# A change to a kernel

A Trainium2 kernel in raw Bass. Each change is traced through the code before it is run; then its result is given, and at the end why.

## The inputs

From the reference program:

~~~python
D_MODEL = 1024
BATCH = 1
SEQ = 1024
DEPTH = 1
GRID_W = 64
N_MEM = 256
HEAD_DIM = 64
NA_HEADS = 8
NA_WIDTH = NA_HEADS * HEAD_DIM
NA_KH = 8
NA_KW = 16
RW_HEADS = 4
RW_WIDTH = RW_HEADS * HEAD_DIM
RW_LORA_W = 64
RW_LORA_A = 64
RW_LORA_G = 128
RW_PROJ = 3 * RW_WIDTH + 2 * RW_LORA_W + 2 * RW_LORA_A + RW_LORA_G
MEM_HEADS = 4
MEM_WIDTH = MEM_HEADS * HEAD_DIM
D_MIX = NA_WIDTH + RW_WIDTH + MEM_WIDTH
P_IN = 3 * NA_WIDTH + RW_PROJ + MEM_WIDTH
MOE_GROUPS = 4
MOE_EXPERTS_PER_GROUP = 4
MOE_EXPERTS = MOE_GROUPS * MOE_EXPERTS_PER_GROUP
MOE_TOP_K = 2
MOE_D_FF = 512
MOE_BLOCK = 128
RMS_EPS = 1e-6
RW_GN_EPS = 64e-5
kernel_name = 'hybrid_natten_rwkv7_hmoe_encoder'
~~~

The reference program's inputs, by name, type and shape:

~~~text
x: float32 [1, 1024, 1024]
mem: float32 [1, 256, 1024]
attn_norm_w: float32 [1, 1024]
w_in: float32 [1, 1024, 2944]
na_q_norm_w: float32 [1, 64]
na_k_norm_w: float32 [1, 64]
na_rpb: float32 [1, 8, 15, 31]
rw_mu_prev: float32 [1, 1152]
rw_mu_next: float32 [1, 1152]
rw_w0: float32 [1, 2, 256]
rw_w2: float32 [1, 2, 64, 256]
rw_a0: float32 [1, 2, 256]
rw_a2: float32 [1, 2, 64, 256]
rw_g2: float32 [1, 128, 256]
rw_k_k: float32 [1, 256]
rw_k_a: float32 [1, 256]
rw_r_k: float32 [1, 4, 64]
rw_ln_w: float32 [1, 256]
rw_ln_b: float32 [1, 256]
mem_norm_w: float32 [1, 1024]
w_mem_kv: float32 [1, 1024, 512]
mem_q_norm_w: float32 [1, 64]
mem_k_norm_w: float32 [1, 64]
w_out: float32 [1, 1024, 1024]
ffn_norm_w: float32 [1, 1024]
moe_w_group: float32 [1, 1024, 4]
moe_b_group: float32 [1, 4]
moe_w_expert: float32 [1, 1024, 16]
moe_b_expert: float32 [1, 16]
moe_w_gate: float32 [1, 16, 1024, 512]
moe_w_up: float32 [1, 16, 1024, 512]
moe_w_down: float32 [1, 16, 512, 1024]
~~~

## The kernel

This version passes the check below. Parts that the changes do not touch are left out, as marked.

~~~python
from contextlib import ExitStack
import math
import concourse.bass as bass
from concourse import mybir
F32 = mybir.dt.float32
I32 = mybir.dt.int32
ALU = mybir.AluOpType
ACT = mybir.ActivationFunctionType
AX = mybir.AxisListType
ds = bass.ds
P = 128
D = 1024
KD = D // P
SEQ = 1024
TT = SEQ // P
NMEM = 256
HD = 64
GRID_W = 64
ROWS = SEQ // GRID_W
KH, KW = 8, 16
NA_PAIRS = 4
RW_PAIRS = 2
MEM_PAIRS = 2
C_Q, C_K, C_V, C_RW, C_MQ, C_ALL = 0, 4, 8, 12, 21, 23
RWC = C_MQ - C_RW
CHUNK = 64
NCH = SEQ // CHUNK
# ... lines 28 to 43 left out
DECAY = math.exp(-0.5)
# ... lines 45 to 53 left out
CCOLS = dict(ident=128, pair_ones=128, ones=128, before=128, fold=64, eps=1, gn_eps=1,
# ... lines 55 to 65 left out
SIDE_Q = 8
NQ = GRID_W // SIDE_Q
LEFT, MID, RIGHT = 0, 1, 2
PITCH, PAD = 32, 8
KEY_WIDTH = [KW, KW + SIDE_Q - 1, KW]
def key_rows(R):
    first = window_start(SIDE_Q * R)
    return first, window_start(SIDE_Q * R + SIDE_Q - 1) + KH - first
def column_start(c):
    return min(max(c - KW // 2, 0), GRID_W - KW)
def key_columns(t):
    first = column_start(SIDE_Q * t)
    return first, column_start(SIDE_Q * t + SIDE_Q - 1) + KW - first
def kind(t):
    return LEFT if t == 0 else RIGHT if t == NQ - 1 else MID
def key_count(v, R):
    return key_rows(R)[1] * key_columns((0, 1, NQ - 1)[v])[1]
COLUMN_ORDER = [0, NQ - 1, *range(1, NQ - 1)]
V_TILES = [(t, R, a) for t in COLUMN_ORDER for R in range(2) for a in range(-(-key_count(kind(t), R) // P))]
# ... lines 85 to 91 stand in the diff
    return i if d == 0 else NCH - 1 - i
def bias_background(pool, s, filled):
    neg = s.inp["neg_fill"].rearrange("c d k -> c (d k)")
    n = 0
    for v in (LEFT, MID, RIGHT):
        e = 2 if v == MID else 4
        for R in range(2):
            flat = s.bias_dram[v, R].rearrange("h q n -> (h q) n").rearrange("(b a e) n -> b a (e n)", a=HALF_P, e=e)
            for b in range(8 // e):
                pool.dma_start(flat[b], neg[:, 0:flat.shape[2]]).then_inc(filled, 16)
                n += 16
    flat = s.bias_columns[MID].rearrange("(a e) k -> a (e k)", e=15)
    pool.dma_start(flat, neg[:, 0:flat.shape[1]]).then_inc(filled, 16)
    return n + 16
def bias_columns(eng, s, v, placed):
    rpb = s.inp["na_rpb"]
    H = 2 * NA_PAIRS
    width, at, skip, run = (KEY_WIDTH[v], 0, KW // 2 - 1, KW) if v == MID else (PITCH, 1, SIDE_Q if v == LEFT else 0, KW + SIDE_Q - 1)
    t = s.bias_columns[MID] if v == MID else s.bias_wide[v]
    dst = bass.AP(t.tensor, at, [[15 * H * width + 1, SIDE_Q], [width, 15 * H], [1, run]])
    src = bass.AP(rpb.tensor, skip, [[0, SIDE_Q], [31, 15 * H], [1, run]])
    eng.dma_start(dst, src).then_inc(placed, 16)
def bias_rows(eng, s, r, placed):
# ... lines 115 to 117 left out
    H = 2 * NA_PAIRS
    for v in (LEFT, MID, RIGHT):
        width = KEY_WIDTH[v]
        n = count * width
        dst = bass.AP(s.bias_dram[v, R].tensor, r % SIDE_Q * SIDE_Q * n + (start - first) * width, [[HALF_P * n, H], [n, SIDE_Q], [1, KH * width]])
        src = bass.AP(s.bias_columns[v].tensor, (start - r + KH - 1) * width, [[15 * width, H], [15 * H * width, SIDE_Q], [1, KH * width]])
        eng.dma_start(dst, src).then_inc(placed, 16)
ORDER = [S_LW, S_K, S_K + 1, S_LA, S_R, S_R + 1, S_LG, S_V, S_V + 1, *range(C_Q, C_Q + 4), *range(C_K, C_K + 4),
# ... lines 126 to 134 left out
SEQUENCE = [(d, p) for p in range(RW_PAIRS) for d in range(2)]
def projection(nc, s):
    with ExitStack() as c:
# ... lines 138 to 142 left out
        unit = [sb(f"unit{d}", [P, NCH, 4, CHUNK]) for d in range(2)]
# ... lines 144 to 146 left out
        ps = c.enter_context(nc.psum_tensor("pj_ps", [P, 2, 2, 512], F32))
        ps_n = c.enter_context(nc.psum_tensor("pj_ps_n", [P, SEQ], F32))
        ps_g = c.enter_context(nc.psum_tensor("pj_ps_g", [P, 2, 512], F32))
# ... lines 150 to 153 left out
        squared, sum_ready, std_ready, normed, own = (sem(n) for n in ("squared", "sum", "std", "normed", "own"))
# ... lines 155 to 157 left out
        cum_ready, exped, exped_part, scaled, kd_ready, bonus_ready, b_ready, unit_ready = (
            sem(n) for n in ("cum", "exped", "exped_part", "scaled", "kd", "bonus", "b", "unit_ready"))
# ... lines 160 to 162 left out
        row_sum, row_std, row_inv, row_normed, row_turned, row_stored = (
            sem("row_" + n) for n in ("sum", "std", "inv", "normed", "turned", "stored"))
# ... lines 165 to 169 left out
        dt = s.mixT[:, 3, :].rearrange("p (g j) -> p g j", j=SIDE)
        w2, a2, g2 = (s.proj[:, 2, n * 256:(n + 1) * 256] for n in range(3))
        kk_sq = [s.proj[:, S_V + p, :] for p in range(RW_PAIRS)]
# ... lines 173 to 175 left out
        cum = [s.proj[:, C_MQ + d, :] for d in range(2)]
        vt = s.proj[:, S_K:S_K + 2, :].rearrange("p n (c v) -> p n c v", v=HD)
# ... lines 178 to 180 left out
        def square(ap):
            return ap.rearrange("p (i j) -> p i j", j=SIDE)
# ... lines 183 to 199 left out
        def chunks(ap):
            return ap.rearrange("p (c t) -> p c t", t=CHUNK)
# ... lines 202 to 211 left out
        def _(pool):
            pool.wait_ge(row_normed, NORM_TILES)
            assert bias_background(pool, s, bias_filled) == BIAS_FILLS
            for p in range(RW_PAIRS):
                pool.wait_ge(kk_ready, p + 1)
                for d in range(2):
# ... lines 218 to 221 left out
                    pool.tensor_tensor(unit[d][:, :, 2, :], chunks(kk(p)), chunks(a[d]), ALU.mult).then_inc(b_ready, 1)
                for d in range(2):
# ... lines 224 to 227 left out
                    for f in (2, 3):
                        pool.tensor_tensor(unit[d][:, :, f, :], unit[d][:, :, f, :], chunks(cum[d]), ALU.mult).then_inc(unit_ready, 1)
                    pool.wait_ge(unit_ready, 2 * j + 2)
                    pool.wait_ge(scaled, 2 * j + 2)
                    pool.dma_start(s.p_dram[2 * d + p].rearrange("c p k -> p c k"), unit[d][:, :, :, :].rearrange("p c f t -> p c (f t)"))\
# ... lines 233 to 236 left out
        def _(sp):
            def through_dram(p, dst):
                sp.wait_ge(a_out, 8 * (p + 1))
                sp.dma_start(bass.AP(s.a_dram.tensor, p * P * SIDE * SIDE, [[SIDE, P], [4 * SIDE * SIDE, 32], [1, SIDE]]), dt).then_inc(a_stored, 16)
# ... lines 241 to 244 left out
            def store_inverses(p):
                sp.wait_ge(finished, p + 1)
                for d, src in enumerate((ti[p], am[p])):
                    sp.dma_start(s.t_dram[p, d * 64:(d + 1) * 64], src[d * 64:(d + 1) * 64, :, :].rearrange("p i j -> p (i j)")).then_inc(t_stored, 16)
# ... lines 249 to 259 left out
            for t, col in enumerate(ORDER[:PLAIN_TILES]):
# ... lines 261 to 297 left out
        def _(pe):
# ... lines 299 to 304 left out
            def lora(lhsT, rhs):
                begin()
                for half in range(2):
                    mm = pe.matmul(ps_g[:, half, :], lhsT, rhs[:, half * 512:(half + 1) * 512], start=True, stop=True)
# ... lines 309 to 311 left out
            def lora_pair(w, rhs, p):
# ... lines 313 to 315 left out
                for half in range(2):
                    for d, dst in enumerate((ps_g[:, half, :], ps_n[:, half * 512:(half + 1) * 512])):
                        mm = pe.matmul(dst, w[d * HD:(d + 1) * HD, p * P:(p + 1) * P], rhs[d * HD:(d + 1) * HD, half * 512:(half + 1) * 512], start=True, stop=True)
                        if half:
# ... lines 320 to 323 left out
            def couplings(d, p):
# ... lines 325 to 329 left out
                for ch in range(NCH):
                    q0, q1 = ch % 2 * CHUNK, (ch % 2 + 1) * CHUNK
                    for h in range(2):
                        p0, p1 = h * HD, (h + 1) * HD
                        mm = pe.matmul(ps_g[q0:q1, h, ch // 2 * CHUNK:(ch // 2 + 1) * CHUNK], unit[d][p0:p1, ch, left, :], unit[d][p0:p1, ch, right, :],
                                       start=True, stop=True)
                mm.then_inc(round_done, 1)
            def turn_values(p, part):
                begin()
                for k in range(8):
                    tok = slice((part * 8 + k) * CHUNK, (part * 8 + k + 1) * CHUNK)
                    for h in range(2):
                        p0, p1 = h * HD, (h + 1) * HD
                        mm = pe.matmul(ps_g[p0:p1, h, k * HD:(k + 1) * HD], s.proj[p0:p1, S_V + p, tok], s.ident[p0:p1, p0:p1], start=True, stop=True)
# ... lines 344 to 353 left out
            def memory_keys(j):
                for k in range(KD):
                    mm = pe.matmul(ps[:, 1, 0, j * NMEM:(j + 1) * NMEM], kv_w[:, k, j * P:(j + 1) * P], memT[:, k, :], start=(k == 0), stop=(k == KD - 1))
                mm.then_inc(kv_done, 1)
            def memory_values(m):
                for k in range(KD):
                    mm = pe.matmul(ps[:, 1, 1, m * 256:(m + 1) * 256], memT[:, k, m * P:(m + 1) * P], kv_w[:, k, 256:512], start=(k == 0), stop=(k == KD - 1))
# ... lines 361 to 383 left out
            for t, half in [(0, 0), (1, 0), (0, 1), (1, 1), *((t, half) for t in range(2, C_ALL) for half in range(2))]:
                if half == 0:
# ... lines 386 to 395 left out
                if t < 2:
                    pe.wait_ge(row_stored, NORM_TILES if half else HALF_READY)
                    if t == 1:
                        pe.wait_ge(values_out if half else keys_out, 2)
                for n in range(KD):
                    if (t, half, n) in between:
                        turn_rows(MEM_TILES + between[t, half, n])
                    if t < PLAIN_TILES:
                        mm = pe.matmul(ps[:, t % 2, half, :], w_tile(t)[:, n, :], s.hT[:, n, half * 512:(half + 1) * 512],
                                       start=(n == 0), stop=(n == KD - 1))
                    else:
                        b = 2 * (t - PLAIN_TILES) + half
                        mm = pe.matmul(ps[:, t % 2, half, :], s.hT[:, n, b * P:(b + 1) * P], w_v[:, n, :], start=(n == 0), stop=(n == KD - 1))
                mm.then_inc(done, 1)
                if half == 0 and t >= 2 and item(t) is not None:
                    item_sums(t)
                now = 2 * t + half + 1
# ... lines 413 to 437 left out
                    turn_values(0, now - 21)
                if now in (34, 35):
                    couplings(now - 34, 1)
                if now in (37, 38):
                    turn_values(1, now - 37)
        @block.scalar
        def _(act):
            def decay(d, p):
                act.wait_ge(round_done, (7 if p else 1) + d)
                src = ps_n[:, :].rearrange("p (a n) -> p a n", a=2) if d and p else ps_g[:, :, :]
                act.activation(lw[d].rearrange("p (a n) -> p a n", a=2), src, ACT.Sigmoid, bias=s.par("w0", 4)[:, 2 * d + p:2 * d + p + 1])\
                    .then_inc(taken, 1)
            def rate(d, p):
                act.wait_ge(round_done, (9 if p else 5) + d)
                src = ps_n[:, :].rearrange("p (a n) -> p a n", a=2) if d else ps_g[:, :, :]
                act.activation(a[d].rearrange("p (a n) -> p a n", a=2), src, ACT.Sigmoid, bias=s.par("a0", 4)[:, 2 * d + p:2 * d + p + 1])\
                    .then_inc(taken, 1)
            def exponents(d, p):
                n = 2 * d + p
                act.wait_ge(cum_ready, 2 * p + d + 1)
                incl = lw[d] if d else cum[d]
                act.activation(unit[d][:, :, 0, :], unit[d][:, :, 0, :], ACT.Exp, scale=-DECAY)
                act.activation(unit[d][:, :, 1, :], chunks(incl), ACT.Exp, scale=-DECAY)
                act.activation(s.ec[:, n, :], chunks(cum[d])[:, :, CHUNK - 1], ACT.Exp, scale=-DECAY).then_inc(exped_part, 1)
                act.wait_ge(exped_part, 2 * p + d + 1)
                act.activation(cum[d], incl, ACT.Exp, scale=DECAY).then_inc(exped, 1)
            def key_square(p):
                act.wait_ge(kk_scaled, p + 1)
                act.activation(kk_sq[p], kk(p), ACT.Square).then_inc(kk_squared, 1)
            def key_root(p):
                act.wait_ge(round_done, 3 + p)
                act.activation(kk_sq[p].rearrange("p (a n) -> p a n", a=2), ps_g[:, :, :], ACT.Sqrt).then_inc(taken, 1)
            def gate(p):
                act.wait_ge(round_done, 13 + p)
                act.activation(s.mixT[:, 4 + p, :].rearrange("p (a n) -> p a n", a=2), ps_g[:, :, :], ACT.Copy).then_inc(taken, 1)
            def values(p, part):
                act.wait_ge(round_done, (19 if p else 15) + part)
                for h in range(2):
                    p0, p1 = h * HD, (h + 1) * HD
                    o = act.activation(vt[p0:p1, p, part * 8:(part + 1) * 8, :].rearrange("p c v -> p (c v)"), ps_g[p0:p1, h, :], ACT.Copy)
                o.then_inc(taken, 1)
            for n in range(NORM_TILES):
# ... lines 480 to 487 left out
                act.activation(row_st[:, n, 1:2], row_st[:, n, 0:1], ACT.Sqrt, bias=s.eps, scale=1.0 / D).then_inc(row_std, 1)
            act.wait_ge(kv_done, 4)
            for m in range(2):
                act.activation(s.mv[:, m, :], ps[:, 1, 1, m * 256:(m + 1) * 256], ACT.Copy).then_inc(values_out, 1)
            for t, col in enumerate(ORDER):
# ... lines 493 to 512 left out
                if item(t) is not None:
# ... lines 514 to 518 left out
                    last = act.activation(std[:, 0:512], ps_n[:, 0:512], ACT.Sqrt, bias=s.eps, scale=1.0 / HD)
                    if ln > 512:
                        for h in range(2):
                            o, p0 = (1 - h) * HD, h * HD
                            last = act.activation(std[p0:p0 + HD, 512:], ps_n[o:o + HD, 512:], ACT.Sqrt, bias=s.eps[p0:p0 + HD, :], scale=1.0 / HD)
# ... lines 524 to 539 left out
                both = ps[:, t % 2, :, :].rearrange("p a b -> p (a b)")
                if t < RW_TILES:
                    act.wait_ge(prepared, 1)
                    act.activation(s.proj[:, col, :], both, ACT.Copy, scale=keep[:, col - C_RW:col - C_RW + 1]).then_inc(out0, 1)
                else:
# ... lines 545 to 549 left out
                    if col < C_K:
                        for R in range(2):
                            o = act.activation(s.proj[:, col, R * 512:(R + 1) * 512].rearrange("p (t r c) -> p r t c", r=SIDE_Q, c=SIDE_Q),
                                               ps[:, t % 2, R, :].rearrange("p (r t c) -> p r t c", r=SIDE_Q, c=SIDE_Q), ACT.Copy)
# ... lines 554 to 578 left out
        def _(dve):
# ... lines 580 to 585 left out
            def shifted(t):
                n = ORDER[t] - C_RW
                src, dst = ps[:, t % 2, :, :].rearrange("p a b -> p (a b)"), s.proj[:, ORDER[t], :]
                dve.wait_ge(out0, t + 1)
                then(dve.scalar_tensor_tensor(out=dst[:, 1:], in0=src[:, :-1], scalar=s.par("mu_p", RWC)[:, n:n + 1], in1=dst[:, 1:],
                                              op0=ALU.mult, op1=ALU.add))
                dve.scalar_tensor_tensor(out=dst[:, :-1], in0=src[:, 1:], scalar=s.par("mu_n", RWC)[:, n:n + 1], in1=dst[:, :-1],
# ... lines 593 to 607 left out
            def cumulate(d, p):
# ... lines 609 to 612 left out
                then(dve.tensor_tensor_scan(cum[d], go, lw[d], 0.0, ALU.mult, ALU.add))
                if d == 0:
                    dve.tensor_tensor(unit[d][:, :, 0, :], chunks(cum[d]), chunks(lw[d]), ALU.subtract).then_inc(cum_ready, 1)
                else:
                    total = chunks(cum[d])[:, :, CHUNK - 1:CHUNK].to_broadcast([P, NCH, CHUNK])
                    then(dve.tensor_tensor(unit[d][:, :, 0, :], total, chunks(cum[d]), ALU.subtract))
                    dve.tensor_tensor(chunks(lw[d]), unit[d][:, :, 0, :], chunks(lw[d]), ALU.add).then_inc(cum_ready, 1)
            def scale_products(d, p):
# ... lines 621 to 623 left out
                dve.tensor_tensor(unit[d][:, :, 0, :], unit[d][:, :, 0, :], chunks(kk(p)), ALU.mult).then_inc(scaled, 1)
                dve.tensor_tensor(unit[d][:, :, 1, :], unit[d][:, :, 1, :], chunks(s.proj[:, S_R + p, :]), ALU.mult).then_inc(scaled, 1)
            def update_key(d, p):
                dve.wait_ge(taken, (9 if p else 5) + d)
                then(dve.tensor_scalar(unit[d][:, :, 3, :], chunks(a[d]), 1.0, s.par("k_a", 2)[:, p:p + 1], ALU.subtract, ALU.mult))
                dve.scalar_tensor_tensor(out=unit[d][:, :, 3, :], in0=unit[d][:, :, 3, :], scalar=1.0, in1=chunks(s.proj[:, S_K + p, :]),
                                         op0=ALU.add, op1=ALU.mult).then_inc(kd_ready, 1)
            def sum_keys(p):
                dve.wait_ge(kd_ready, 2 * p + 2)
                dve.wait_ge(scaled, 4 * p + 4)
                then(dve.tensor_tensor(chunks(key_sum[p]), unit[0][:, :, 3, :], unit[1][:, :, 3, :], ALU.add))
                dve.scalar_tensor_tensor(out=s.proj[:, S_R + p, :], in0=key_sum[p], scalar=s.par("r_k", 2)[:, p:p + 1],
                                         in1=s.proj[:, S_R + p, :], op0=ALU.mult, op1=ALU.mult).then_inc(bonus_ready, 1)
            def mask(d, p):
# ... lines 638 to 640 left out
                for q in range(4):
                    p0, p1 = q * SIDE, (q + 1) * SIDE
                    out = dt[p0:p1, d * 16:(d + 1) * 16, :].rearrange("p (h k) j -> p h k j", h=2)
                    src = ps_g[p0:p1, :, :].rearrange("p h (k c) -> p h k c", c=CHUNK)[:, :, :, q % 2 * SIDE:(q % 2 + 1) * SIDE]
                    below = s.below[p0:p1, :].unsqueeze(1).unsqueeze(1).to_broadcast([SIDE, 2, 8, SIDE])
                    dve.tensor_tensor(out, src, below, ALU.mult).then_inc(a_out, 1)
                dve.wait_ge(a_out, 8 * p + 4 * d + 4)
                dve.sem_inc(taken, 1)
            def identity(p):
# ... lines 650 to 654 left out
                then(dve.memset(flat[:, 0:SIDE * SIDE:SIDE + 1], 1.0))
# ... lines 656 to 675 left out
            for n in range(1, NORM_TILES):
                norm_rows(n)
                store_rows(n - 1)
                if n == MEM_TILES + 3:
                    dve.wait_ge(kv_done, 2)
                    for j in range(2):
                        dve.tensor_copy(s.mkT[:, j, :], ps[:, 1, 0, j * NMEM:(j + 1) * NMEM]).then_inc(keys_out, 1)
            store_rows(NORM_TILES - 1)
            dve.tensor_copy(s.key_rows[:, :], s.keys)
            for n, name in enumerate(("naq_w", "mq_w")):
# ... lines 686 to 690 left out
            then(dve.memset(chunks(go)[:, :, 0:1], 0.0))
# ... lines 692 to 749 left out
HALF_P = P // 2
BASE = [0, 2 * HALF_P]
def attention(nc, s):
    with ExitStack() as c:
# ... lines 754 to 759 left out
        tables = [sb(f"table{v}", [P, NA_PAIRS, sum(key_count(v, R) for R in range(2))]) for v in range(3)]
# ... lines 761 to 792 left out
        def values(i):
            return [n for n, (t, R, a) in enumerate(V_TILES) if t == COLUMN_ORDER[i]]
        def landed(i):
            return 16 * sum(len(values(m)) for m in range(i % V_SLOTS, i + 1, V_SLOTS))
        @block.sync
        def _(sp):
# ... lines 799 to 804 left out
            for v in (LEFT, RIGHT, MID):
                at = 0
                for R in range(2):
                    keys = key_count(v, R)
                    src = s.bias_dram[v, R].rearrange("(j a) q n -> a q j n", a=2)
                    for h in range(2):
# ... lines 811 to 813 left out
                        sp.dma_start(tables[v][p0:p0 + HALF_P, :, at:at + keys], src[h]).then_inc(table_in[v], 16)
                    at += keys
        @block.gpsimd
        def _(pool):
            pool.memset(s.ring[:, :, :, :], 0.0).then_inc(s.ring_zeroed, 1)
# ... lines 819 to 822 left out
            for i, t in enumerate(COLUMN_ORDER):
                for m, n in enumerate(values(i)):
# ... lines 825 to 829 left out
                    pool.indirect_dma_start(out=vring[i % V_SLOTS * 5 + m][0:rows, :], out_offset=None, in_=s.v_dram,
                                            in_offset=bass.IndirectOffsetOnAxis(ap=s.key_rows[0:rows, n:n + 1], axis=0)).then_inc(s.v_in[i % V_SLOTS], 16)
        @block.tensor
        def _(pe):
            def scores(k):
# ... lines 835 to 837 left out
                for R in range(2):
                    n = keys_of(k, R)
                    r0, nr = key_rows(R)
                    c0, width = key_columns(t)
                    for h in range(2):
                        p0, p1 = h * HALF_P, (h + 1) * HALF_P
                        o0 = slot(R, h) * HALF_P
                        q = s.proj[p0:p1, (C_MQ if mem else C_Q) + j, (R * NQ + t) * HALF_P:(R * NQ + t + 1) * HALF_P]
                        if mem:
                            mm = pe.matmul(ps_s[o0:o0 + HALF_P, k % 2, R, 0:n], q, s.mkT[p0:p1, j, :], start=True, stop=True)
                        else:
                            grid = s.proj[p0:p1, C_K + j, :].rearrange("p (r c) -> p r c", c=GRID_W)
                            mm = pe.matmul(ps_s[o0:o0 + HALF_P, k % 2, R, 0:n].rearrange("p (r c) -> p r c", c=width), q,
                                           grid[:, r0:r0 + nr, c0:c0 + width], start=True, stop=True)
                mm.then_inc(scored, 1)
            def turn(k):
# ... lines 854 to 856 left out
                for R in range(2):
                    for a in range(pieces(k, R)):
                        o0 = a % 2 * HALF_P
                        for b in range(2):
                            p0, p1 = b * HALF_P, (b + 1) * HALF_P
                            mm = pe.matmul(ps_t[o0:o0 + HALF_P, b, BASE[R] + a // 2 * HALF_P:BASE[R] + (a // 2 + 1) * HALF_P],
                                           pr(k, R)[p0:p1, k % 3, a * HALF_P:(a + 1) * HALF_P], diag[p0:p1, k % 2, R, :], start=True, stop=True)
# ... lines 864 to 895 left out
        def _(dve):
# ... lines 897 to 914 left out
            def scale(k):
# ... lines 916 to 920 left out
                dve.tensor_tensor(diag[:, k % 2, :, :], s.fold.unsqueeze(1).to_broadcast([P, 2, HALF_P]),
# ... lines 922 to 931 left out
            for x in range(N + 4):
                if x < N:
                    bias(x)
                if 1 <= x <= N:
                    scale(x - 1)
                if x >= 4:
                    store(x - 4)
        @block.scalar
        def _(act):
            for x in range(N + 2):
                if x < N:
                    for R in range(2):
                        act.wait_ge(biased, 2 * x + R + 1)
                        if x >= 3 and R == 0:
                            act.wait_ge(turned, x - 2)
                        n = keys_of(x, R)
                        act.activation(pr(x, R)[:, x % 3, 0:n], ssb[R][:, x % 2, 0:n], ACT.Exp, bias=nm[:, x % 2, R:R + 1], scale=-1.0,
                                       accum_out=rs[:, x % 3, R:R + 1]).then_inc(exped, 1)
                if x >= 2:
                    k = x - 2
                    act.wait_ge(turned, k + 1)
                    if k >= 2:
# ... lines 954 to 969 stand in the diff
    with ExitStack() as c:
        def sb(name, shape):
            return c.enter_context(nc.sbuf_tensor("sc_" + name, shape, F32))
        def sem(name):
            return c.enter_context(nc.semaphore("sc_" + name))
        vt = s.proj[:, S_K:S_K + 2, :].rearrange("p n (c v) -> p n c v", v=HD)
        yb = s.proj[:, 0:2, :].rearrange("p n t -> p (n t)").rearrange("p (c n v) -> p c n v", n=RW_PAIRS, v=HD)
        room = s.wd[0].rearrange("p k n -> p (k n)")
        lm = room[:, 0:12 * NU * HD].rearrange("p (b n f v) -> p b n f v", b=2, n=NU, f=6)
        room = s.wd[1].rearrange("p k n -> p (k n)")
# ... lines 980 to 985 stand in the diff
        W, FIRST, LOW, U, Y, STATE = (HD * n for n in range(6))
        prods, masked, pre_scaled = (sem(n) for n in ("products", "masked", "pre_scaled"))
        w_sum, w_out, first_sum, first_out, low_sum, low_out, u_sum, u_out, y_sum, y_out, s_out = (
            sem(n) for n in ("w_sum", "w_out", "first_sum", "first_out", "low_sum", "low_out", "u_sum", "u_out", "y_sum", "y_out", "s_out"))
        y_summed, y_centred, y_squared, y_spread, y_rooted, y_inverted, y_scaled = (
            sem("y_" + n) for n in ("summed", "centred", "squared", "spread", "rooted", "inverted", "scaled"))
        def final_y(i):
            return yb[:, NCH - 1 - i:i + 1:2 * i + 1 - NCH, :, :]
        nc.all_engine_barrier()
        block = c.enter_context(nc.Block())
        @block.sync
        def _(sp):
            def load_piece(n):
                k, half = n // 2, slice(n % 2 * 512, n % 2 * 512 + 512)
                if k < KD:
                    sp.dma_start(s.w_out[:, k, half], s.inp["w_out"][k * P:(k + 1) * P, half]).then_inc(s.w_out_in, 16)
                else:
                    t = k - KD
                    sp.dma_start(s.x1[:, t, half], s.inp["x"][t * P:(t + 1) * P, half]).then_inc(s.x1_in[t // 2], 16)
            def load_pieces(i):
                load_piece(2 * (i - 2))
                if i >= 3:
                    sp.wait_ge(low_sum, NU * (i - 1))
                load_piece(2 * (i - 2) + 1)
            for i in range(2, NCH):
# ... lines 1011 to 1016 stand in the diff
                load_pieces(i)
            for i in range(NCH, NCH + 2):
                sp.wait_ge(y_sum, NU * (i - 2))
# ... lines 1020 to 1081 stand in the diff
                    for m, right in enumerate((wu[:, n, 3, :], vt[:, p, ch, :])):
                        for p0, p1 in HEADS:
                            pe.matmul(ps[p0:p1, n, 1, STATE:STATE + HD], lm[p0:p1, b, n, 4 + m, :], right[p0:p1, :], start=(m == 0), stop=(m == 1))
                    for m, (left, right) in enumerate(((f[:, n, 1, :], st[:, n, :]), (lm[:, b, n, 1, :], wu[:, n, 3, :]), (lm[:, b, n, 3, :], vt[:, p, ch, :]))):
                        for p0, p1 in HEADS:
                            mm = pe.matmul(ps[p0:p1, n, 1, Y:Y + HD], left[p0:p1, :], right[p0:p1, :], start=(m == 0), stop=(m == 2))
                    mm.then_inc(y_sum, 1)
        @block.vector
        def _(dve):
            def mask(i, n):
                at = i * NU + n
                dve.wait_ge(prods, at + 1)
                if i >= 2:
                    dve.wait_ge(y_sum, at - 2 * NU + 1)
                dve.tensor_tensor(lm[:, i % 2, n, :, :].rearrange("p f c -> p (f c)"), ps[:, n, 0, 0:6 * HD], s.l_mask[UNITS[n][0]], ALU.mult).then_inc(masked, 1)
            def centre(i):
                at = i - FINAL + 1
                dve.wait_ge(y_out, NU * (i + 1))
# ... lines 1100 to 1103 left out
                for side, ch in enumerate((NCH - 1 - i, i)):
                    dve.scalar_tensor_tensor(out=yb[:, ch], in0=moment[:, i % 3, MEAN, side].unsqueeze(2).to_broadcast([P, RW_PAIRS, HD]), scalar=-1.0 / HD,
                                             in1=yb[:, ch], op0=ALU.mult, op1=ALU.add).then_inc(y_centred, 1)
# ... lines 1107 to 1112 left out
            def scale(i):
# ... lines 1114 to 1120 left out
                dve.tensor_tensor(final_y(i), final_y(i), moment[:, i % 3, RATE].unsqueeze(3).to_broadcast([P, 2, RW_PAIRS, HD]), ALU.mult).then_inc(y_scaled, 1)
            def statistics(i):
                if i - 3 >= FINAL:
                    scale(i - 3)
                if FINAL <= i - 2 < NCH:
                    spread(i - 2)
                if FINAL <= i - 1 < NCH:
                    centre(i - 1)
            dve.memset(st[:, :, :], 0.0).then_inc(s_out, NU)
            for n in range(NU):
                mask(0, n)
            for i in range(NCH):
                statistics(i)
                if i + 1 < NCH:
                    mask(i + 1, 0)
                    mask(i + 1, 1)
                for n in range(NU):
                    at = i * NU + n
                    dve.wait_ge(low_sum, at + 1)
                    dve.tensor_tensor(wu[:, n, 2, :], ps[:, n, 1, LOW:LOW + HD], wu[:, n, 0, :], ALU.add).then_inc(low_out, 1)
                if i + 1 < NCH:
                    mask(i + 1, 2)
                    mask(i + 1, 3)
                for n, (d, p) in enumerate(UNITS):
                    at, ch = i * NU + n, step_chunk(i, d)
                    dve.wait_ge(y_sum, at + 1)
                    dve.wait_ge(pre_scaled, at + 1)
                    dve.scalar_tensor_tensor(out=st[:, n, :], in0=ps[:, n, 1, STATE:STATE + HD], scalar=s.ec[:, n, ch:ch + 1], in1=stp[:, n, :],
                                             op0=ALU.mult, op1=ALU.add).then_inc(s_out, 1)
                    if i < NCH // 2:
                        dve.tensor_copy(yb[:, ch, p, :], ps[:, n, 1, Y:Y + HD]).then_inc(y_out, 1)
                    else:
                        dve.tensor_tensor(yb[:, ch, p, :], ps[:, n, 1, Y:Y + HD], yb[:, ch, p, :], ALU.add).then_inc(y_out, 1)
        @block.scalar
        def _(act):
# ... lines 1156 to 1161 left out
            def root(i):
# ... lines 1163 to 1166 left out
                act.activation(moment[:, i % 3, ROOT], moment[:, i % 3, VAR], ACT.Sqrt, bias=s.gn_eps, scale=1.0 / HD).then_inc(y_rooted, 1)
            def statistics(i):
                if FINAL <= i - 2 < NCH:
                    root(i - 2)
                if FINAL <= i - 1 < NCH:
                    square(i - 1)
            for i in range(NCH):
                for n, (d, p) in enumerate(UNITS):
                    act.wait_ge(s_out, i * NU + n + 1)
                    act.activation(stp[:, n, :], st[:, n, :], ACT.Copy, scale=s.ec[:, n, step_chunk(i, d):step_chunk(i, d) + 1]).then_inc(pre_scaled, 1)
                    act.wait_ge(w_sum, i * NU + n + 1)
                    act.activation(wu[:, n, 0, :], ps[:, n, 1, W:W + HD], ACT.Copy).then_inc(w_out, 1)
                for n in range(NU):
                    act.wait_ge(first_sum, i * NU + n + 1)
                    act.activation(wu[:, n, 1, :], ps[:, n, 1, FIRST:FIRST + HD], ACT.Copy, scale=-1.0).then_inc(first_out, 1)
                for n in range(NU):
                    act.wait_ge(u_sum, i * NU + n + 1)
                    act.activation(wu[:, n, 3, :], ps[:, n, 1, U:U + HD], ACT.Copy, scale=-1.0).then_inc(u_out, 1)
                statistics(i)
MEAN, VAR, ROOT, RATE = range(4)
FINAL = NCH // 2
ATTENTION, RWKV = (0, 1, 2, 3, 6, 7), (4, 5)
EARLY = 2
def out_products(pe, s, t, half, chunks):
    for k in chunks:
        mm = pe.matmul(s.ps_out[:, t % 2, half * 512:(half + 1) * 512], s.mixT[:, k, t * P:(t + 1) * P],
                       s.w_out[:, k, half * 512:(half + 1) * 512], start=(k == ATTENTION[0]), stop=(k == RWKV[-1]))
    return mm
def rwkv_out(nc, s):
    with ExitStack() as c:
# ... lines 1197 to 1199 left out
        pair_ps = [c.enter_context(nc.psum_tensor(f"ro_ps{p}", [P, SEQ], F32)) for p in range(RW_PAIRS)]
# ... lines 1201 to 1203 left out
        LAST = NCH - 1
        def final_y(i):
            return yb[:, NCH - 1 - i:i + 1:2 * i + 1 - NCH, :, :]
        block = c.enter_context(nc.Block())
        yb = s.proj[:, 0:2, :].rearrange("p n t -> p (n t)").rearrange("p (c n v) -> p c n v", n=RW_PAIRS, v=HD)
        @block.tensor
        def _(pe):
            def turn(p):
                for i in range(NCH):
                    for p0, p1 in HEADS:
                        mm = pe.matmul(pair_ps[p][p0:p1, i * CHUNK:(i + 1) * CHUNK], yb[p0:p1, i, p, :], s.fold[p0:p1, :], start=True, stop=True)
                mm.then_inc(turned, 1)
            def bonus_sums(p):
                pe.wait_ge(stored, p + 1)
                for half in range(2):
                    mm = pe.matmul(pair_ps[p][:, half * 512:(half + 1) * 512], s.pair_ones, s.proj[:, S_BONUS[p], half * 512:(half + 1) * 512], start=True, stop=True)
# ... lines 1220 to 1223 left out
            for p in range(RW_PAIRS):
# ... lines 1225 to 1231 left out
        def _(act):
            act.wait_ge(centred, 2)
            act.activation(s.sq[:, LAST % 2], final_y(LAST), ACT.Square).then_inc(squared, 1)
            for n, i in enumerate((LAST - 1, LAST)):
                act.wait_ge(spread, n + 1)
                act.activation(s.moment[:, i % 3, ROOT], s.moment[:, i % 3, VAR], ACT.Sqrt, bias=s.gn_eps, scale=1.0 / HD).then_inc(rooted, 1)
            for p in range(RW_PAIRS):
                act.wait_ge(turned, p + 1)
                act.activation(yt[:, p, :], pair_ps[p][:, :], ACT.Identity, scale=s.par("ln_w", 2)[:, p:p + 1], bias=s.par("ln_b", 2)[:, p:p + 1]).then_inc(stored, 1)
        @block.vector
        def _(dve):
            def scale(i, count):
                dve.reciprocal(s.moment[:, i % 3, RATE], s.moment[:, i % 3, ROOT]).then_inc(inverted, 1)
                dve.wait_ge(inverted, count)
                dve.tensor_tensor(final_y(i), final_y(i), s.moment[:, i % 3, RATE].unsqueeze(3).to_broadcast([P, 2, RW_PAIRS, HD]), ALU.mult).then_inc(scaled, 1)
            dve.tensor_reduce(s.moment[:, LAST % 3, MEAN], final_y(LAST), AX.X, ALU.add).then_inc(summed, 1)
            dve.wait_ge(summed, 1)
            for side, ch in enumerate((0, LAST)):
                dve.scalar_tensor_tensor(out=yb[:, ch], in0=s.moment[:, LAST % 3, MEAN, side].unsqueeze(2).to_broadcast([P, RW_PAIRS, HD]), scalar=-1.0 / HD,
                                         in1=yb[:, ch], op0=ALU.mult, op1=ALU.add).then_inc(centred, 1)
            dve.tensor_reduce(s.moment[:, (LAST - 1) % 3, VAR], s.sq[:, (LAST - 1) % 2], AX.X, ALU.add).then_inc(spread, 1)
            scale(LAST - 2, 1)
# ... lines 1254 to 1256 left out
            scale(LAST - 1, 2)
            dve.wait_ge(rooted, 2)
            dve.wait_ge(centred, 2)
            scale(LAST, 3)
            for p in range(RW_PAIRS):
# ... lines 1262 to 1274 left out
def out_projection_router(nc, s):
    with ExitStack() as c:
# ... lines 1277 to 1285 left out
        st = sb("st", [P, 2, 4])
# ... lines 1287 to 1341 left out
        def _(pool):
            pool.wait_ge(cleared, 16)
            pool.wait_ge(tok_ready, 1)
            for g in range(PAIRS):
                pool.wait_ge(placed, g + 1)
                for t in (2 * g, 2 * g + 1):
                    for k in range(2):
                        pool.indirect_dma_start(out=s.tok_dram, out_offset=bass.IndirectOffsetOnAxis(ap=slot[:, k, t:t + 1], axis=0),
# ... lines 1350 to 1354 left out
        def _(pe):
# ... lines 1356 to 1360 left out
            for t in range(TT + 2):
                if t < TT:
                    if t >= 2:
                        pe.wait_ge(added, 2 * (t - 1))
                    for half in range(2):
                        out_products(pe, s, t, half, RWKV if t < EARLY else ATTENTION + RWKV).then_inc(done, 1)
# ... lines 1367 to 1388 left out
        def _(dve):
# ... lines 1390 to 1404 left out
            def choose(g):
                two = slice(2 * g, 2 * g + 2)
                gl, el, oh = lg[:, two, 0:NG], lg[:, two, NG:], s.oh[:, :, two, :]
# ... lines 1408 to 1422 left out
                link(dve.tensor_reduce(s.chosen[:, :, two], t16[:, :, :, :], AX.X, ALU.add))
            def weigh(g):
                two = slice(2 * g, 2 * g + 2)
# ... lines 1426 to 1434 left out
            def place(g):
                two = slice(2 * g, 2 * g + 2)
# ... lines 1437 to 1444 left out
                dve.tensor_copy(slot[:, :, two], slotf[:, :, :]).then_inc(placed, 1)
# ... lines 1446 to 1458 left out
            for t in range(TT + 2):
                if t < TT:
                    if t % 2 == 0:
                        dve.wait_ge(s.x1_in[t // 2], 64)
                    for half in range(2):
                        dve.wait_ge(done, 2 * t + half + 1)
                        x = s.x1[:, t, half * 512:(half + 1) * 512]
                        dve.tensor_tensor(x, s.ps_out[:, t % 2, half * 512:(half + 1) * 512], x, ALU.add).then_inc(added, 1)
                    dve.wait_ge(rooted, t + 1)
                    dve.reciprocal(st[:, t % 2, 2:3], st[:, t % 2, 1:2]).then_inc(inverted, 1)
# ... lines 1469 to 1490 left out
        def _(act):
            def exponents(g):
                act.wait_ge(shifted, g + 1)
                act.activation(t4b[:, :, :], t4b[:, :, :], ACT.Exp).then_inc(group_exp, 1)
                act.wait_ge(second_peak, g + 1)
                act.activation(e2v[:, :], e2v[:, :], ACT.Exp).then_inc(second_exp, 1)
            for t in range(TT + 2):
                if t < TT:
# ... lines 1499 to 1503 left out
                    act.activation(sq[:, :], s.x1[:, t, :], ACT.Square, accum_out=st[:, t % 2, 0:1]).then_inc(summed, 1)
                    act.wait_ge(summed, t + 1)
                    act.activation(st[:, t % 2, 1:2], st[:, t % 2, 0:1], ACT.Sqrt, bias=s.eps, scale=1.0 / D).then_inc(rooted, 1)
# ... lines 1507 to 1522 left out
def expert_rows(s, pool, e):
    pool.indirect_dma_start(out=s.expert_x[:, e % 2, :], out_offset=None, in_=s.h_dram,
                            in_offset=bass.IndirectOffsetOnAxis(ap=s.idx[:, e, ROW_READ:ROW_READ + 1], axis=0)).then_inc(s.x_in[e % 2], 16)
def experts(nc, s):
    with ExitStack() as c:
# ... lines 1528 to 1555 left out
        py = c.enter_context(nc.psum_tensor("ex_py", [P, 2, 512], F32))
        wg, wu, wd = s.wg, s.wu, s.wd
# ... lines 1558 to 1593 left out
        def _(pool):
# ... lines 1595 to 1616 left out
            def gather(turn):
                u = turn % 2
                pool.indirect_dma_start(out=xo[0:ROW, u, :], out_offset=None, in_=s.h_dram,
                                        in_offset=bass.IndirectOffsetOnAxis(ap=idx_u[0:ROW, turn, ROW_READ:ROW_READ + 1], axis=0)).then_inc(xo_in[u], 16)
# ... lines 1621 to 1649 left out
            def rest(b, i, turn):
                u = turn % 2
                pool.indirect_dma_start(out=acc_o, out_offset=None, in_=halves,
                                        in_offset=bass.IndirectOffsetOnAxis(ap=idx_u[:, turn, HALF_READ:HALF_READ + 1], axis=0)).then_inc(s.half_in[u], 16)
# ... lines 1654 to 1854 left out
def hybrid_layer(nc, inp, consts, params, out):
# ... lines 1856 to 1866 left out
    s.p_dram = dram("products", (4, NCH, P, 4 * CHUNK))
# ... lines 1868 to 1876 left out
    s.ident, s.pair_ones, s.ones, s.before, s.fold = (const(n) for n in ("ident", "pair_ones", "ones", "before", "fold"))
# ... lines 1878 to 1880 left out
    with top:
# ... lines 1882 to 1887 left out
        s.unit_in, s.ring_in = ([top.enter_context(nc.semaphore(f"{name}{u}")) for u in range(k)] for name, k in (("unit_in", 3), ("ring_in", 4)))
# ... lines 1889 to 1893 left out
        s.proj = top.enter_context(nc.sbuf_tensor("proj", [P, C_ALL, SEQ], F32))
        s.units = [s.proj[:, t, :].rearrange("p (n f c) -> p n f c", n=len(UNITS), f=4) for t in (S_LW, S_LA, C_ALL - 1)]
        s.ring = s.proj[:, S_LG, :].rearrange("p (u n c) -> p u n c", u=4, n=len(UNITS))
        s.ec = top.enter_context(nc.sbuf_tensor("ec", [P, 4, NCH], F32))
        with ExitStack() as c_mem:
            s.mkT = c_mem.enter_context(nc.sbuf_tensor("mkT", [P, 2, NMEM], F32))
            s.mv = c_mem.enter_context(nc.sbuf_tensor("mv", [P, 2, 256], F32))
            s.key_rows = c_mem.enter_context(nc.sbuf_tensor("key_rows", [P, VCOLS], I32))
# ... lines 1902 to 1910 left out
        s.count = top.enter_context(nc.sbuf_tensor("count", [P, NE], F32))
        def weights(ap):
            return ap.rearrange("p a n -> p (a n)").rearrange("p (k f) -> p k f", k=KD)
        wd = top.enter_context(nc.sbuf_tensor("wd", [P, 2, KF, D], F32))
        s.wg = [weights(s.proj[:, 14:18, :]), weights(s.mixT[:, 0:4, :])]
        s.wu = [weights(s.proj[:, 18:22, :]), weights(s.mixT[:, 4:8, :])]
# ... lines 1917 to 1921 left out
        s.w_out = c_mix.enter_context(nc.sbuf_tensor("w_out", [P, KD, D], F32))
# ... lines 1923 to 1935 left out
def constants(np):
# ... lines 1937 to 1950 left out
    for name, before in (("f", lambda a, b: a < b), ("b", lambda a, b: a > b)):
# ... lines 1952 to 1958 left out
    for n, (t, R, a) in enumerate(V_TILES):
        r0, rows = key_rows(R)
# ... lines 1961 to 1995 left out
~~~

## The check

Each version is built for the chip and then run in the instruction-level simulator with its race detector on. The run must end, and the outputs must be finite and agree with the reference within bounds. A version can fail by a data race, a semaphore race, a deadlock, NaN or inf, wrong values, a read of memory that it has not written, or a refusal by the build. The simulator fills memory that was never written with NaN and refuses most reads of bytes that still belong to an earlier tile. The race detector takes semaphore waits and drains, with what follows from them, as order. Queue order serves between TensorE's matmuls and transposes, except in the row-tile case below; on another engine it does not order a compute instruction's write after an earlier compute instruction's read, whatever the distance. It also counts as data races, when nothing orders them, two engines on one PSUM bank and 32-partition quadrant, reads included; two matmuls from different row tiles of one tiling mode into one bank and quadrant; and two Pool instructions in which different Q7 cores both read or both write the same 16 partitions, the cores being counted from each operand's start partition. A wait on an engine's compute instruction covers its earlier compute instructions. Most reads of SBUF or PSUM bytes last written under another tensor's name are refused, padding included.

## Change 1, to the kernel above

~~~diff
--- before.py
+++ after.py
@@ -85,7 +85,7 @@
 S_PROD = 0
 S_R, S_K, S_V, S_LW, S_LA, S_LG = (C_RW + n for n in (0, 2, 4, 6, 7, 8))
 S_BONUS = (S_R, S_R + 1)
-UNITS = [(d, p) for d in range(2) for p in range(RW_PAIRS)]
+UNITS = [(d, p) for p in range(RW_PAIRS) for d in range(2)]
 HALVES = [(h, half) for h in range(2) for half in range(2)]
 SIDE = 32
 def step_chunk(i, d):
@@ -954,16 +954,25 @@
                         act.wait_ge(summed, k - 1)
                     cols = BASE[1] + -(-pieces(k, 1) // 2) * HALF_P
                     act.activation(ptb[:, k % 2, :, 0:cols], ps_t[:, :, 0:cols], ACT.Copy).then_inc(pt_ready, 1)
+def opposite(p0, d):
+    return (p0, p0 + HD) if d == 0 else (HD - p0, P - p0)
+def products_landed(i):
+    return sum(32 if m < 2 else 64 for m in range(i % 3, i + 1, 3))
 def load_products(sp, s, i):
     for d in range(2):
         src = bass.AP(s.p_dram.tensor, (2 * d * NCH + step_chunk(i, d)) * P * 4 * CHUNK, [[4 * CHUNK, P], [NCH * P * 4 * CHUNK, 2], [1, 4 * CHUNK]])
-        sp.dma_start(s.units[i % 3][:, 2 * d:2 * d + 2, :, :].rearrange("p n f t -> p n (f t)"), src).then_inc(s.unit_in[i % 3], 16)
+        sp.dma_start(s.units[i % 3][:, d::2, :, :].rearrange("p n f t -> p n (f t)"), src).then_inc(s.unit_in[i % 3], 16)
+def load_crossed(sp, s, i):
+    for p0, p1 in HEADS:
+        src = bass.AP(s.p_dram.tensor, ((2 * NCH + step_chunk(i, 1)) * P + HD - p0) * 4 * CHUNK, [[4 * CHUNK, HD], [NCH * P * 4 * CHUNK, 2], [1, 4 * CHUNK]])
+        sp.dma_start(s.crossed[p0:p1, i % 2, :, :, :].rearrange("p n f t -> p n (f t)"), src).then_inc(s.unit_in[i % 3], 16)
 def load_inverses(sp, s, i):
-    for q, (h, half) in enumerate(HALVES):
+    for h, half in HALVES:
         for d in range(2):
             matrix = ((d * 2 + h) * NCH + step_chunk(i, d)) * 2 + half
             src = bass.AP(s.t_dram.tensor, matrix * SIDE * SIDE, [[SIDE, SIDE], [P * SIDE * SIDE, 2], [1, SIDE]])
-            sp.dma_start(s.ring[q * SIDE:(q + 1) * SIDE, i % 4, 2 * d:2 * d + 2, half * SIDE:(half + 1) * SIDE], src).then_inc(s.ring_in[i % 4], 16)
+            r0 = opposite(h * HD, d)[0] + half * SIDE
+            sp.dma_start(s.ring[r0:r0 + SIDE, i % 4, d::2, half * SIDE:(half + 1) * SIDE], src).then_inc(s.ring_in[i % 4], 16)
 HEADS = [(0, HD), (HD, P)]
 def scan(nc, s):
     NU = len(UNITS)
@@ -980,6 +989,7 @@
         wu, st, stp, sq = (room[:, a * HD:b * HD] for a, b in ((0, 4 * NU), (4 * NU, 5 * NU), (5 * NU, 6 * NU), (6 * NU, 6 * NU + 4 * RW_PAIRS)))
         wu = wu.rearrange("p (n f v) -> p n f v", n=NU, f=4)
         st, stp = (t.rearrange("p (n v) -> p n v", n=NU) for t in (st, stp))
+        s.crossed = room[:, 2048:3072].rearrange("p (u n f t) -> p u n f t", u=2, n=RW_PAIRS, f=4)
         sq = s.sq = sq.rearrange("p (b a n v) -> p b a n v", b=2, a=2, n=RW_PAIRS)
         moment = s.moment
         ps = c.enter_context(nc.psum_tensor("sc_ps", [P, NU, 2, 512], F32))
@@ -1011,6 +1021,7 @@
                 if i >= 3:
                     sp.wait_ge(y_sum, NU * (i - 2))
                 load_products(sp, s, i)
+                load_crossed(sp, s, i)
                 if i >= 4:
                     sp.wait_ge(u_sum, NU * (i - 3))
                 load_inverses(sp, s, i)
@@ -1020,62 +1031,80 @@
                 load_pieces(i)
         @block.tensor
         def _(pe):
-            def products(i, n):
-                if n == 0:
-                    pe.wait_ge(s.unit_in[i % 3], 32 * (i // 3 + 1))
-                f = s.units[i % 3]
-                if i:
-                    pe.wait_ge(masked, (i - 1) * NU + n + 1)
-                for m in range(2):
-                    for p0, p1 in HEADS:
-                        pe.matmul(ps[p0:p1, n, 0, m * P:(m + 1) * P].rearrange("p (f t) -> p f t", f=2), f[p0:p1, n, 2 + m, :], f[p0:p1, n, 0:2, :],
-                                  start=True, stop=True)
-                for m in range(2):
-                    for p0, p1 in HEADS:
-                        mm = pe.matmul(ps[p0:p1, n, 0, 2 * P + m * HD:2 * P + (m + 1) * HD], f[p0:p1, n, 2 + m, :], s.fold[p0:p1, :], start=True, stop=True)
-                mm.then_inc(prods, 1)
-            for n in range(NU):
-                products(0, n)
+            def factors(i, n):
+                d, p = UNITS[n]
+                crossed = d == 1 and i >= 2
+                f = s.crossed[:, i % 2, p, :, :] if crossed else s.units[i % 3][:, n, :, :]
+                return f, [(p0, opposite(p0, crossed)) for p0, p1 in HEADS]
+            def products(i, p):
+                if p == 0:
+                    pe.wait_ge(s.unit_in[i % 3], products_landed(i))
+                for n in (2 * p, 2 * p + 1):
+                    f, sides = factors(i, n)
+                    if i:
+                        pe.wait_ge(masked, (i - 1) * NU + n + 1)
+                    for m in range(2):
+                        for p0, (o0, o1) in sides:
+                            pe.matmul(ps[o0:o1, n, 0, m * P:(m + 1) * P].rearrange("p (f t) -> p f t", f=2), f[p0:p0 + HD, 2 + m, :], f[p0:p0 + HD, 0:2, :],
+                                      start=True, stop=True)
+            def turn_factors(i, p):
+                for n in (2 * p, 2 * p + 1):
+                    f, sides = factors(i, n)
+                    for m in range(2):
+                        for p0, (o0, o1) in sides:
+                            mm = pe.matmul(ps[o0:o1, n, 0, 2 * P + m * HD:2 * P + (m + 1) * HD], f[p0:p0 + HD, 2 + m, :], s.fold[p0:p0 + HD, :], start=True, stop=True)
+                    mm.then_inc(prods, 1)
+            for p in range(RW_PAIRS):
+                products(0, p)
+                turn_factors(0, p)
             for i in range(NCH):
                 f, t_inv, b = s.units[i % 3], s.ring[:, i % 4], i % 2
-                for n, (d, p) in enumerate(UNITS):
-                    at, ch = i * NU + n, step_chunk(i, d)
-                    pe.wait_ge(masked, at + 1)
-                    pe.wait_ge(s_out, at + 1)
-                    if i:
-                        pe.wait_ge(y_out, at - NU + 1)
-                    for p0, p1 in HEADS:
-                        pe.matmul(ps[p0:p1, n, 1, W:W + HD], f[p0:p1, n, 0, :], st[p0:p1, n, :], start=True, stop=False)
-                    for p0, p1 in HEADS:
-                        mm = pe.matmul(ps[p0:p1, n, 1, W:W + HD], lm[p0:p1, b, n, 2, :], vt[p0:p1, p, ch, :], start=False, stop=True)
-                    mm.then_inc(w_sum, 1)
+                for p in range(RW_PAIRS):
+                    two = (2 * p, 2 * p + 1)
+                    for n in two:
+                        at, d = i * NU + n, UNITS[n][0]
+                        pe.wait_ge(masked, at + 1)
+                        pe.wait_ge(s_out, at + 1)
+                        if i:
+                            pe.wait_ge(y_out, at - NU + 1)
+                        for p0, p1 in HEADS:
+                            o0, o1 = opposite(p0, d)
+                            pe.matmul(ps[o0:o1, n, 1, W:W + HD], f[p0:p1, n, 0, :], st[p0:p1, n, :], start=True, stop=False)
+                    for n in two:
+                        d = UNITS[n][0]
+                        for p0, p1 in HEADS:
+                            o0, o1 = opposite(p0, d)
+                            mm = pe.matmul(ps[o0:o1, n, 1, W:W + HD], lm[p0:p1, b, n, 2, :], vt[p0:p1, p, step_chunk(i, d), :], start=False, stop=True)
+                        mm.then_inc(w_sum, 1)
                 if i + 1 < NCH:
                     products(i + 1, 0)
+                    turn_factors(i + 1, 0)
                 pe.wait_ge(s.ring_in[i % 4], 128 * (i // 4 + 1))
-                for n in range(NU):
+                for n, (d, p) in enumerate(UNITS):
                     at = i * NU + n
                     pe.wait_ge(w_out, at + 1)
                     for p0, p1 in HEADS:
-                        mm = pe.matmul(ps[p0:p1, n, 1, FIRST:FIRST + HD], t_inv[p0:p1, n, :], wu[p0:p1, n, 0, :], start=True, stop=True)
+                        o0, o1 = opposite(p0, d)
+                        mm = pe.matmul(ps[o0:o1, n, 1, FIRST:FIRST + HD], t_inv[p0:p1, n, :], wu[p0:p1, n, 0, :], start=True, stop=True)
                     mm.then_inc(first_sum, 1)
                 if i + 1 < NCH:
                     products(i + 1, 1)
-                for n in range(NU):
+                for n, (d, p) in enumerate(UNITS):
                     at = i * NU + n
                     pe.wait_ge(first_out, at + 1)
                     for p0, p1 in HEADS:
-                        mm = pe.matmul(ps[p0:p1, n, 1, LOW:LOW + HD], lm[p0:p1, b, n, 0, :], wu[p0:p1, n, 1, :], start=True, stop=True)
+                        o0, o1 = opposite(p0, d)
+                        mm = pe.matmul(ps[o0:o1, n, 1, LOW:LOW + HD], lm[p0:p1, b, n, 0, :], wu[p0:p1, n, 1, :], start=True, stop=True)
                     mm.then_inc(low_sum, 1)
                 if i + 1 < NCH:
-                    products(i + 1, 2)
-                for n in range(NU):
+                    turn_factors(i + 1, 1)
+                for n, (d, p) in enumerate(UNITS):
                     at = i * NU + n
                     pe.wait_ge(low_out, at + 1)
                     for p0, p1 in HEADS:
-                        mm = pe.matmul(ps[p0:p1, n, 1, U:U + HD], t_inv[p0:p1, n, :], wu[p0:p1, n, 2, :], start=True, stop=True)
+                        o0, o1 = opposite(p0, d)
+                        mm = pe.matmul(ps[o0:o1, n, 1, U:U + HD], t_inv[p0:p1, n, :], wu[p0:p1, n, 2, :], start=True, stop=True)
                     mm.then_inc(u_sum, 1)
-                if i + 1 < NCH:
-                    products(i + 1, 3)
                 for n, (d, p) in enumerate(UNITS):
                     at, ch = i * NU + n, step_chunk(i, d)
                     pe.wait_ge(u_out, at + 1)
~~~

### Trace

**Step 1. Hunks in order.**
- `UNITS` goes from d-major to p-major: (0,0), (1,0), (0,1), (1,1).
- New `opposite` and `products_landed`. `load_products` writes `d::2` of `s.units[i % 3]`.
- New `load_crossed` fills `s.crossed` slot `i % 2` and increments `unit_in[i % 3]`.
- `load_inverses` puts direction 1's inverses in the other half of the partitions of `s.ring`.
- `s.crossed` is a view of `room[:, 2048:3072]`, where `room` comes from `wd[1]`.
- The sync loop calls `load_crossed` for i from 2.
- The tensor block splits `products` and `turn_factors` per pair. W, FIRST, LOW and U write `opposite(p0, d)`. The new `products_landed(i)` replaces the old wait value.

**Step 2. Space and layout of `s.crossed`.** `wd` has shape [P, 2, KF, D]. With F = 512 and P = 128, KF is 4, so `room` has 4096 columns. With NU = 4 and HD = 64, `wu` takes 0:1024, `st` 1024:1280, and `stp` 1280:1536. `sq` ends at column (24 + 8)·64 = 2048. The new view needs 2·2·4·64 = 1024 columns, so 2048:3072 is disjoint and in range. The tensor name stays that of `wd`.

**Step 3. Semaphore counts on `unit_in`.** Steps 0 and 1 load with `load_products` alone, two DMAs, 32. Later steps add two more, 64. `products_landed` gives 32 for i = 0 and 1, 64 for i = 2, 32 + 64 = 96 for i = 3, and 32 + 4·64 + 64 = 352 for i = 15 (m = 0, 3, 6, 9, 12, 15). Can a later load fill an earlier wait? The load for i = 6 waits `y_sum` ≥ 16, that is, steps 0 to 3 are done. `products(3, 0)` passed its wait of 96 in step 2. Each wait is on the full total, which the Trainium skill's DMA page requires before all data counts as landed. The counts agree.

**Step 4. Reuse of the crossed slots.** Slot 0 is read for step 2 by `products(2, p)` and `turn_factors(2, p)`, both issued in step 1 before the U matmuls. The load for i = 4 waits `y_sum` ≥ NU·2 = 8, whose last increment is a matmul after those reads. Slot 1 has the same distance: the load for i = 5 waits for 12, after the step 3 products issued in step 2. The load for i = 2 has no earlier reader of slot 0. Its data is waited for by 64 on `unit_in[2]`. `units[4 % 3]` was last read by Y of step 1, also covered by 8.

**Step 5. Which head is where, direction 1.** `load_crossed` reads source partition `HD - p0` into partition p0, and the product goes to `opposite(p0, True)` = `HD - p0`. So `lm` holds each head at its natural partitions. For i < 2 the natural units go to natural outputs, with the same result. W reads natural operands and writes the opposite half, so `wu[..., 0, :]` is opposite. The ring is loaded opposite, so FIRST pairs opposite with opposite and writes natural. LOW takes natural `lm` and `wu` slot 1 and writes opposite, matching `wu` slot 0 in the add. U returns to natural, matching `st`, `vt` and `lm` in STATE and Y. The permutation is consistent. For direction 0 `opposite` is the identity. The DRAM offset `2 * NCH` with step `NCH * P * 4 * CHUNK` selects matrices 2 and 3, which is `s.p_dram[2 * d + p]` for d = 1.

**Step 6. Ring addresses.** For h = 0, d = 1, half = 1, `r0` is 64 + 32 = 96. The column block is half·32. The diagonal-block pattern is unchanged, so the zeros of `s.ring` remain where needed. Four halves times two directions times 16 gives 128 per load, as `128 * (i // 4 + 1)` waits for.

**Step 7. Row tiles into one bank and quadrant.** In bank (n, 1) for n = 1, W, FIRST, LOW and U send rows 0:64 to partitions 64:128. STATE and Y send rows 0:64 to partitions 0:64. Is the change of row tile ordered? STATE waits `u_out`, which follows `u_sum`, so it is. Next W waits `y_out` at `at - NU + 1`, which follows Y. In bank (n, 0) the change from natural at i = 1 to crossed at i = 2 waits `masked` ≥ 4 + n + 1. These close.

**Step 8. Engines on one bank.** FIRST waits `w_out`, LOW waits `first_out`, U waits `low_out`, STATE waits `u_out`, W waits `s_out` and `y_out`. `turn_factors` writes bank (n, 0) after `products` passed the `masked` wait, and `mask` reads after `prods`. The W accumulation starts with `start=True` and its second part follows with no other group opened in the same bank.

**Step 9. Deadlock.** The vector queue in step i needs `prods` for units 0 and 1 of step i+1, issued after all W. It then gives `low_out` 0 to 3, then needs units 2 and 3, issued after LOW and before U. LOW does not depend on those masks. Scalar needs `s_out` for n, then `w_sum` for n. W for unit 0 now sits behind `s_out` of unit 1, which the vector engine gives from the previous step. No cycle is present.

**Step 10. Other users of the unit index.** `mask` uses `UNITS[n][0]`, and `yb` and `vt` use p, so they follow the new order. What about `s.ec`? The writer, unchanged, is `n = 2 * d + p` followed by `act.activation(s.ec[:, n, :], chunks(cum[d])...)`. Slot 1 therefore holds (0,1) and slot 2 holds (1,0). The readers in `scan` are `scale=s.ec[:, n, step_chunk(i, d):...]` and `scalar=s.ec[:, n, ch:ch + 1]`, with n from `enumerate(UNITS)`. After the change n = 1 means (1,0) and reads the decay of (0,1), while n = 2 means (0,1) and reads that of (1,0). Units 0 and 3 keep their slots. No hunk touches the writer or these readers.

**Step 11. Effect.** For units 1 and 2 at i = 0, the state is `ps·ec + stp` with another head pair's and direction's chunk decay. The keys in `lm` were scaled by `exp(DECAY·cum)` of their own decay, so the wrong factor does not cancel. From step 1 on, W and Y read the wrong state, for half of the units. The factors are written, finite exponentials of negative sums, so neither unwritten data nor a race arises. Growth to inf over 16 steps is possible but not indicated.

**Step 12. Weighing.** Semaphores, slots, row tiles and the partition crossing hold. The `s.ec` index mismatch is met on every schedule and should show as finite outputs beyond the bound.

Verdict before the run: it gives wrong values (chance of passing: 4 in 100).

### Result

The version produced NaN or inf.

~~~text
NonfiniteError: unnamed has 7 nonfinite elements, 0.1708984375%
~~~

## Trying a fix

Step 10 found this fault; the message's 7 nonfinite elements fit a growth to inf that step 11 allowed, 0.1708984375% meaning 7 of 4096. The writer of `s.ec` must number its slots as `UNITS` does: one line there mends both readers in `scan`.

~~~diff
--- before.py
+++ after.py
@@ -454,5 +454,5 @@
                     .then_inc(taken, 1)
             def exponents(d, p):
-                n = 2 * d + p
+                n = 2 * p + d
                 act.wait_ge(cum_ready, 2 * p + d + 1)
                 incl = lw[d] if d else cum[d]
~~~

With `2 * p + d` the decay of (1,0) stands in slot 1 and that of (0,1) in slot 2, as both readers expect. `s.p_dram` keeps its d-major order, which the loads assume. No wait, count or space changes. The remaining risks are a left-out user of `s.ec` in the old order and a fault in the crossing of partitions that the growth hid; the printed addresses and waits agree, so both seem small. Chance of passing: 88 in 100.

The patched version passed the check.

The run confirms that `s.ec` slots in the order of `UNITS` end the nonfinite values, with every printed part of the change kept; the patched version was not run on a chip. The patch cures the fault, adds no wait and gives up nothing. "Must" in the cause is too strong: the two readers in `scan` could instead index slot `2 * d + p`. The run does not show where the first nonfinite value arose.

## Why change 1 failed

The deciding rule is the index arithmetic in the code: a buffer filled by position in a list has to be read by that same position. Before the change `UNITS` was d-major, so its nth pair stood at 2d + p, exactly where `exponents` wrote. No wait was involved. A chip would scale by the same foreign decay, so its results would be harmed too.

The trace in hindsight. Step 10 found the real cause, but step 11 drew the wrong symptom from it. It said "Growth to inf over 16 steps is possible but not indicated" and leaned on `s.ec` holding finite exponentials. That shows the factor is finite, not the product it should tame.

The printed code indicated growth. `act.activation(cum[d], incl, ACT.Exp, scale=DECAY)` makes the factor by which Pool multiplies factors 2 and 3, and `s.ec` is meant to shrink the result again. `DECAY` is about 0.607 and `CHUNK` is 64. `lw` is a sigmoid, so a chunk's growth is bounded only by exp(38.8), about 7e16. A foreign decay can leave part of it in `st`, which `in1=stp` carries on.

At that bound three uncancelled chunks would already exceed fp32's limit of 3.4e38. The actual decays are not printed, so overflow was a strong candidate rather than a certainty, and NaN or inf deserved to rank above finite wrong values. Step 12 repeated the error of step 11 by expecting finite outputs, and so did the verdict.

The recounts of steps 2 to 4 hold: `sq` ends at 2048, `unit_in` reaches 352 at i = 15, and the loads wait for `y_sum` 8, 12 and 16. The pass of the patched version showed no second fault behind the first.

To carry over. When a change reorders an index list, check every buffer indexed by position in it, including writers in earlier phases. If the misread value is a decay that cancels exponentially scaled factors in a recurrence, bound the uncancelled growth over all steps before choosing between wrong values and inf.
